# A change to a kernel

A Trainium2 kernel in Tile for eight cores. Each change is traced through the code before it is run; then its result is given, and at the end why.

## The inputs

From the reference program:

~~~python
D_MODEL = 1024
BATCH = 1
SEQ = 128
DEPTH = 1
DEC_BATCH = 1
DEC_SEQ = 2048
PAST_LEN = 128
GRID_W = 64
EPS = 1e-6
A_WIDTH = D_MODEL // 2
A_HEADS = 4
A_DV = A_WIDTH // A_HEADS
A_KWIDTH = A_WIDTH // 2
A_DK = A_KWIDTH // A_HEADS
A_RANK = 16
A_TAU = 16.0
A_CHUNK = 64
B_WIDTH = D_MODEL // 4
B_KSIZE = 31
C_WIDTH = D_MODEL // 4
C_HEADS = 4
C_HEAD_DIM = C_WIDTH // C_HEADS
C_CHUNK = 128
MIX_WIDTH = A_WIDTH + B_WIDTH + C_WIDTH
D_FF = 4 * D_MODEL
N_MOD = 6
IN_SPLITS = (
    A_KWIDTH,
    2 * A_KWIDTH,
    2 * A_KWIDTH + A_WIDTH,
    2 * A_KWIDTH + 2 * A_WIDTH,
    2 * A_KWIDTH + 2 * A_WIDTH + 2 * A_RANK,
    2 * A_KWIDTH + 2 * A_WIDTH + 2 * A_RANK + 2 * B_WIDTH,
)
IN_WIDTH = 2 * A_KWIDTH + 2 * A_WIDTH + 2 * A_RANK + 2 * B_WIDTH + 2 * C_WIDTH
kernel_name = "hybrid_gla_conformer_gmlp_diffusion_step"
_drawn_inputs = setup_float32
def setup_float32(seed: int = 0) -> dict:
    key = jax.random.key(0)
    ks = jax.random.split(key, 32)
    f32 = jnp.float32
    L = DEPTH
    def nrm(k, shape, scale):
        return jax.random.normal(k, shape, f32) * scale
    return {
        "x_prompt": nrm(ks[0], (BATCH, SEQ, D_MODEL), 1.0),
        "x_sample": nrm(ks[1], (DEC_BATCH, DEC_SEQ, D_MODEL), 1.0),
        "c": nrm(ks[2], (DEC_BATCH, D_MODEL), 1.0),
        "state_gla": nrm(ks[3], (DEC_BATCH, DEPTH, 2, A_HEADS, A_DK, A_DV), 1.0),
        "c_ctx": nrm(ks[4], (D_MODEL,), 1.0),
        "w_mod": nrm(ks[5], (L, D_MODEL, N_MOD * D_MODEL), 0.5 * D_MODEL ** -0.5),
        "b_mod": nrm(ks[6], (L, N_MOD * D_MODEL), 0.05),
        "norm1_g": 1.0 + nrm(ks[7], (L, D_MODEL), 0.05),
        "w_in": nrm(ks[8], (L, D_MODEL, IN_WIDTH), D_MODEL ** -0.5),
        "w_a_gate": nrm(ks[9], (L, 2, A_RANK, A_KWIDTH), A_RANK ** -0.5),
        "b_a_gate": nrm(ks[10], (L, 2, A_KWIDTH), 0.5),
        "a_norm_g": 1.0 + nrm(ks[11], (L, A_DV), 0.05),
        "w_dw": nrm(ks[12], (L, B_KSIZE, 1, B_WIDTH), B_KSIZE ** -0.5),
        "b_ln_g": 1.0 + nrm(ks[13], (L, B_WIDTH), 0.05),
        "b_ln_b": nrm(ks[14], (L, B_WIDTH), 0.05),
        "c_ln_g": 1.0 + nrm(ks[15], (L, C_WIDTH), 0.05),
        "c_ln_b": nrm(ks[16], (L, C_WIDTH), 0.05),
        "w_s": nrm(ks[17], (L, C_HEADS, C_CHUNK, C_CHUNK), C_CHUNK ** -0.5),
        "b_s": 1.0 + nrm(ks[18], (L, C_HEADS, C_CHUNK), 0.1),
        "w_out": nrm(ks[19], (L, MIX_WIDTH, D_MODEL), MIX_WIDTH ** -0.5),
        "norm2_g": 1.0 + nrm(ks[20], (L, D_MODEL), 0.05),
        "w_ff1": nrm(ks[21], (L, D_MODEL, D_FF), D_MODEL ** -0.5),
        "w_ff2": nrm(ks[22], (L, D_FF, D_MODEL), D_FF ** -0.5),
        "final_g": 1.0 + nrm(ks[23], (D_MODEL,), 0.05),
    }
def setup_float32(seed=0):
    import zlib
    import numpy as np
    out = dict(_drawn_inputs(seed))
    spreads = {}
    factors = {'state_gla': 8.0,
     'a_norm_g': 6.779,
     'b_ln_g': 8.0,
     'b_ln_b': 8.0,
     'c_ln_g': 8.0,
     'c_ln_b': 8.0,
     'b_s': 5.139,
     'norm2_g': 4.658}
    for name, (base, spread) in spreads.items():
        noise = np.random.default_rng([zlib.crc32(name.encode()), seed]).standard_normal(out[name].shape)
        drawn = base * np.exp(spread * noise) if base else spread * noise
        out[name] = __import__('jax').numpy.asarray(drawn.astype(out[name].dtype))
    for name, factor in factors.items():
        out[name] = (out[name] * factor).astype(out[name].dtype)
    return out
def setup_inputs():
    return {k: jnp.asarray(v).astype(jnp.bfloat16) for k, v in setup_float32(0).items()}
~~~

## The kernel

This version passes the check below. Parts that the changes do not touch are left out, as marked.

~~~python
import concourse.bass as bass
from concourse import mybir
from concourse.replica_groups import get_cc_xor_peer_info
BF = mybir.dt.bfloat16
F32 = mybir.dt.float32
AF = mybir.ActivationFunctionType
ALU = mybir.AluOpType
EPS = 1e-6
NARM = 512
ALL = [list(range(8))]
def input_shard_spec():
    eight = ("core_a", "core_b", "hbm")
# ... lines 13 to 18 left out
def kernel(tc, ins, outs):
    nc = tc.nc
    PE, ACT, DVE, POOL, SP = nc.tensor, nc.scalar, nc.vector, nc.gpsimd, nc.sync
    y_prompt, y_sample, new_state = outs
    W_IN, W_OUT, W_F1 = 0, 41984, 41984 + 16384
    NOSYNC = mybir.DependencyInfo(mybir.DependencyClass.NoSync, mybir.DependencyReason.SCHED_ONLY)
    SYNC = mybir.DependencyInfo(mybir.DependencyClass.Sync, mybir.DependencyReason.DATA)
    def after(later, earlier, why):
        tc.add_manual_dep(later.ins, earlier.ins.name, SYNC, reason=why)
    with (
        tc.tile_pool(name="wp", bufs=1) as wp,
        tc.tile_pool(name="keep", bufs=1) as kp,
        tc.psum_pool(name="ps", bufs=8) as pp,
    ):
        def ps(shape, dtype=F32, name="ps"):
            return pp.tile(shape, dtype, name=name, tag="ps")
# ... lines 35 to 38 left out
        def mt(shape, dtype, name, bufs=None, tag=None):
            tag = tag or name
            return mp.tile(shape, dtype, name=name, tag=tag) if bufs is None else mp.tile(
                shape, dtype, name=name, tag=tag, bufs=bufs)
# ... lines 43 to 47 left out
        mhalf = kt([128, 1], F32, "mhalf")
# ... lines 49 to 51 left out
        gate, trig = [], []
        def load(out, in_):
            d = SP.dma_start(out=out, in_=in_)
            if len(stream) >= DEPTH:
                after(d, stream[-DEPTH], "at most two weight loads in flight")
            elif gate and len(stream):
                after(d, gate[0], "weights behind the first exchange")
            stream.append(d)
        ENG = mybir.EngineType
        order = tc.manual_schedule(engines={ENG.PE, ENG.Activation, ENG.DVE, ENG.SP})
        order.__enter__()
        zt = mt([128, 128], BF, "zt")
        DVE.memset(zt[:], 0.0)
        wg = mt([33, 512], BF, "wg")
# ... lines 66 to 73 stand in the diff
        wmod = ins["w_mod"][0]
        xsrc = ins["x_sample"]
        vkeys = ("c", "c_ctx", "b_mod", "norm1_g", "norm2_g", "final_g", "b_ln_g", "b_ln_b", "a_norm_g", "c_ln_g",
                 "c_ln_b")
        voff, vn_, off = {}, {}, 0
        for key in vkeys:
            voff[key] = off
            n = 1
            for d in ins[key].shape:
# ... lines 83 to 86 left out
        def vload(eng, key):
            src = ins[key]
            full = src[:] if len(src.shape) == 1 else src[:].flatten()
            o = voff[key]
            dst = vst[0][o:o + vn_[key], :] if o < 58 else vst[1][o - 58:o - 58 + vn_[key], :]
            eng.dma_start(out=dst, in_=full.rearrange("(r p) -> r p", p=128))
        ACT.dma_start(out=xs[0][:], in_=xsrc[0, 0:128, :])
        vload(SP, "c")
        vload(SP, "c_ctx")
        nc.scalar.preload_act_table_set("gelu_apprx_tanh_and_others")
# ... lines 97 to 106 stand in the diff
                           pattern=[[-1, 128]], channel_multiplier=1)
        def vec(key, i=0, n=1):
            return vT[:, voff[key] + i:voff[key] + i + n]
        warm = ps([128, 128])
        def keep_warm(n):
            for _ in range(n):
                PE.matmul(warm[:], zt[:], zt[:], start=True, stop=True)
        keep_warm(26)
        vT = kt([128, 83], F32, "vT")
        cps = ps([128, 2], BF)
        PE.transpose(cps[:], vst[0][0:2, :], ident[0:2, 0:2])
        cth = mt([128, 2], F32, "cth")
        ACT.activation(out=cth[:], in_=cps[:], func=AF.Tanh, scale=0.5)
        chalf = mt([128, 2], F32, "chalf")
        DVE.tensor_single_scalar(out=chalf[:], in_=cps[:], scalar=0.5, op=ALU.mult)
        scT = mt([128, 2], BF, "scT")
        DVE.scalar_tensor_tensor(out=scT[:], in0=cth[:], scalar=1.0, in1=chalf[:], op0=ALU.add, op1=ALU.mult)
        keep_warm(5)
        def modmm(wm, nch, warm_at=None):
            mps = ps([128, nch, 2])
            for i in range(nch):
                if i == warm_at:
# ... lines 129 to 139 stand in the diff
                trig.append(cc.last_trigger)
                cc.wait_inc(recv, inc, acquire=[every[:]])
            return every
# ... lines 143 to 149 stand in the diff
            return t
        ss = mt([128, 3, 2], F32, "ss")
        rs = mt([128, 3], F32, "rs")
        dg = []
        def queue(p):
            if trig:
                tc.add_manual_dep(p.ins, trig[-1].ins.name, NOSYNC, reason="in this order")
# ... lines 157 to 185 stand in the diff
                PE.matmul(xhp[i][k // 4][:, k % 4, :], xs[i][:, k * 128:(k + 1) * 128], dg[i][:], start=(k % 4 == 0),
                          stop=True, skip_group_check=True)
        def staged(i, m, copy):
# ... lines 189 to 196 stand in the diff
        normed(1)
        staged(1, 0, ACT.copy)
# ... lines 199 to 206 stand in the diff
                                 in1=vec("norm1_g", 0, 8).unsqueeze(1).to_broadcast([128, 2, 8]))
        win = ins["w_in"][0].rearrange("(k p) n -> p k n", p=128)
        groups = {"lr": (1536, 1568), "k": (256, 512), "v": (512, 1024), "q": (0, 256), "glu": (1568, 2080),
                  "uv": (2080, 2592), "g": (1024, 1536)}
        wi = {}
        o = W_IN
        for g, (a, b) in groups.items():
            kk = 8 if b - a <= 256 else 4
            wi[g] = []
            for h in range(8 // kk):
                t = wp.tile([128, kk, b - a], BF, name=f"wi_{g}{h}", offset=o)
# ... lines 218 to 224 left out
        def W(g, k, a, b):
            kk = wi[g][0].shape[1]
            return wi[g][k // kk][:, k % kk, a:b]
        load_win("lr")
        load_win("k")
        SP.dma_start(out=wg[0:16, 0:256], in_=ins["w_a_gate"][0, 0])
        SP.dma_start(out=wg[16:32, 256:512], in_=ins["w_a_gate"][0, 1])
        SP.dma_start(out=wg[32:33, :], in_=ins["b_a_gate"][:].flatten().rearrange("(o n) -> o n", o=1))
        load_win("v")
        wds = ins["w_dw"][0].rearrange("t o (g c) -> t (o g) c", c=32)
        for t in range(4):
            n = 8 if t < 3 else 7
            SP.dma_start(out=wdr[0:n, :, t, :], in_=wds[t::4])
        wsr = mt([128, 4, 128], BF, "wsr")
        SP.dma_start(out=wsr[:], in_=ins["w_s"][0].rearrange("h p q -> p h q"))
        bsb = mt([128, 2, 128], BF, "bsb")
        for g in range(2):
            SP.dma_start(out=bsb[g * 64:(g + 1) * 64], in_=ins["b_s"][0].rearrange("(ct g) p -> g ct p", g=2)[g]
# ... lines 243 to 249 stand in the diff
        for h in range(2):
            load(wm2[:, 2048 * h:2048 * h + 2048], wmod[:, 2048 + 2048 * h:4096 + 2048 * h])
# ... lines 252 to 265 stand in the diff
            base = W_F1 + j * 16384 if j < 3 else W_IN
            for q in range(4):
                t = wp.tile([128, 8, 256], BF, name=f"f1_{j}{q}", offset=base + q * 4096)
# ... lines 269 to 275 stand in the diff
                           pattern=[[1, 128]], channel_multiplier=-1)
        POOL.affine_select(out=msk[:, 1, :], in_=msk[:, 1, :], compare_op=ALU.is_ge, fill=0.0, base=0,
                           pattern=[[-1, 128]], channel_multiplier=1)
        half = mt([128, 2], BF, "half")
        POOL.memset(half[:], 1.0 / 16)
        POOL.affine_select(out=half[:, 0:1], in_=half[:, 0:1], compare_op=ALU.is_ge, fill=0.0, base=63,
                           pattern=[[0, 1]], channel_multiplier=-1)
        POOL.affine_select(out=half[:, 1:2], in_=half[:, 1:2], compare_op=ALU.is_ge, fill=0.0, base=-64,
                           pattern=[[0, 1]], channel_multiplier=1)
        lrT = mt([33, 384], BF, "lrT")
        POOL.memset(lrT[32:33, :], 1.0)
# ... lines 287 to 296 left out
        xcpad = mt([128, 2, 476], BF, "xcpad")
        POOL.memset(xcpad[:], 0.0)
        sfx = mt([128, 9, 4], F32, "sfx")
        POOL.memset(sfx[:], 1.0)
        cmpt = mt([128, 2, 15], F32, "cmpt")
# ... lines 302 to 334 stand in the diff
            for k in range(8):
# ... lines 336 to 352 stand in the diff
            ACT.activation(out=lx[:], in_=lx[:], func=AF.Exp, scale=-1.0)
            ACT.activation(out=lx[:], in_=lx[:], func=AF.Ln, bias=1.0)
            t = mt([128, 512], BF, f"la{c}")
            DVE.scalar_tensor_tensor(out=t[:], in0=lps[c][:], scalar=0.0, in1=lx[:], op0=ALU.min, op1=ALU.subtract)
            la.append(t)
# ... lines 358 to 364 stand in the diff
            t = mt([128, 512], BF, f"vN{c}")
# ... lines 366 to 372 stand in the diff
        bps = []
        def cumul(c):
            bp = ps([128, 4, 128])
            for zh in range(4):
                PE.matmul(bp[:, zh, :], la[c][:, zh * 128:(zh + 1) * 128], tri[:, zh // 2, :], start=True, stop=True)
            tp = tot[c // 2][:, c % 2]
            for zh in range(4):
                PE.matmul(tp[:, zh, :], la[c][:, zh * 128:(zh + 1) * 128], half[:], start=True, stop=True)
            bps.append(bp)
        kd = []
        def decayed_k(c):
            e = mt([128, 4, 128], BF, f"en{c}", tag=f"en{c % 2}")
# ... lines 385 to 392 stand in the diff
        ACT.activation(out=et[:, 0:2], in_=tot[0][:], func=AF.Exp)
        es = mt([128, 3, 4], F32, "es")
        for z in range(2):
# ... lines 396 to 401 left out
        def ends(c):
            ke = mt([128, 4, 128], BF, "ke", bufs=2)
# ... lines 404 to 407 left out
        def turned(ke, copy):
            kp_ = ps([128, 4, 128], BF)
            for zh in range(4):
                PE.transpose(kp_[:, zh, :], ke[:, zh, :], ident[:])
            kn = mt([128, 4, 128], BF, "kn", bufs=2)
            copy(out=kn[:], in_=kp_[:])
            return kn
        def sums(c, kn):
            kv = ps([128, 4, 128])
            for zh in range(4):
                for g in range(2):
                    h = 2 * (zh % 2) + g
                    PE.matmul(kv[g * 64:g * 64 + 64, zh, :], kn[:, zh, g * 64:g * 64 + 64],
                              vN[c][:, h * 128:(h + 1) * 128], start=True, stop=True)
# ... lines 422 to 440 stand in the diff
        msg = mt([128, 4, 129], BF, "msg")
        DVE.tensor_tensor(out=msg[:, :, 128], in0=D[:, 0, :], in1=D[:, 1, :], op=ALU.mult)
        buf = mt([128, 1536], F32, "buf", tag="xh")
# ... lines 444 to 446 left out
        for z in range(2):
            near, far = z, 1 - z
            ACT.copy(out=A0s[:, 2 * z:2 * z + 2, :], in_=kvs[near][:, 2 * z:2 * z + 2, :])
            for zh in range(2 * z, 2 * z + 2):
                DVE.scalar_tensor_tensor(out=msg[:, zh, 0:128], in0=A0s[:, zh, :], scalar=et[:, far, zh, 1 - z:2 - z],
                                         in1=kvs[far][:, zh, :], op0=ALU.mult, op1=ALU.add)
        evs = mt([128, 8, 516], BF, "evs")
        with tc.collective(replica_groups=ALL, shared_outs=[evs[:]], sems=1) as cc:
            (recv,) = cc.sems
            inc = cc.remote_dma_broadcast_einops(evs[:], msg[:].rearrange("p a b -> p (a b)"), remote_sem=recv,
                                                 repeat="R p f -> S p R f")
            cc.wait_inc(recv, inc, acquire=[evs[:]])
        mod32 = mt([128, 32], BF, "mod32")
        DVE.tensor_tensor(out=mod32[:], in0=ident[:, 0:32], in1=ident[:, 32:64], op=ALU.add)
        for g in range(2, 4):
            DVE.tensor_tensor(out=mod32[:], in0=mod32[:], in1=ident[:, 32 * g:32 * g + 32], op=ALU.add)
        cwp = ps([128, 8, 8])
        for g in range(8):
            PE.matmul(cwp[:, g, :], wdr[:, g].rearrange("q t c -> q (t c)"), ident[0:8, 0:8], start=True, stop=True)
        cw = mt([128, 8, 8], BF, "cw")
        DVE.tensor_single_scalar(out=cw[:], in_=cwp[:], scalar=0.5, op=ALU.mult)
        dgw = wp.tile([128, 8, 8, 32], BF, name="dgw", offset=W_F1 + 2 * 16384)
# ... lines 469 to 477 stand in the diff
            DVE.tensor_copy(out=es[:, 2, zz], in_=et[:, 2, zz, 1 - z])
        decayed_k(2)
        ke2 = ends(2)
        qd = []
        for c in range(3):
            ep = mt([128, 4, 128], BF, "ep", bufs=2)
# ... lines 484 to 486 left out
            tq = mt([128, 4, n], BF, f"qd{c}")
            for z in range(2):
                e = ep[:, 2 * z:2 * z + 2, bass.ds(pid * 16, 16)] if c == 2 else ep[:, 2 * z:2 * z + 2, :]
                DVE.tensor_tensor(out=tq[:, 2 * z:2 * z + 2, :], in0=e, in1=qT[:, :, q0:q0 + n], op=ALU.mult)
            qd.append(tq)
        eD = mt([128, 4], F32, "eD")
# ... lines 493 to 533 stand in the diff
        cen_d = mt([128, 128], BF, "cen_d")
        DVE.tensor_tensor(out=cen_d[:], in0=ident[:], in1=cen_o[:], op=ALU.add)
        wsT = mt([128, 4, 128], BF, "wsT", tag="wg")
        tp = ps([128, 4, 128], BF)
        for h in range(4):
            PE.transpose(tp[:, h, :], wsr[:, h, :], ident[:])
        ACT.copy(out=wsT[:], in_=tp[:])
        xT = kt([128, 8, 272], BF, "xT")
        raws = [ps([128, 4, 256], BF) for _ in range(2)]
# ... lines 543 to 545 left out
        DVE.tensor_copy(out=xT[:, 0:4, 16:272], in_=raws[0][:])
        ACT.copy(out=xT[:, 4:8, 16:272], in_=raws[1][:])
        rsw = ps([128, 2, 128])
        for ct in range(2):
# ... lines 550 to 552 left out
        for ct in range(2):
# ... lines 554 to 556 left out
        DVE.tensor_copy(out=wso[:], in_=wsT[:, :, bass.ds(pid * 16, 16)])
        bso = mt([128, 2, 16], F32, "bso")
        DVE.tensor_copy(out=bso[:], in_=bsf[:, :, bass.ds(pid * 16, 16)])
        kv2 = sums(2, kn2)
        Ap = mt([128, 4, 128], BF, "Ap", tag="en1")
        ACT.copy(out=Ap[:], in_=kv2[:])
# ... lines 563 to 567 left out
        DVE.tensor_copy(out=msko[:], in_=msk[:, :, bass.ds(pid * 16, 16)])
        am = [[None, None] for _ in range(3)]
        for c in range(3):
            n = 16 if c == 2 else 128
            m = msko if c == 2 else msk
            aps = [ps([128, 4, n]) for g in range(2)]
            for zh in range(4):
                for g in range(2):
                    sl = slice(g * 64, g * 64 + 64)
                    PE.matmul(aps[g][:, zh, :], kd[c][sl, zh, :], qd[c][sl, zh, :], start=True, stop=True)
            for g in range(2):
                t = mt([128, 4, n], BF, f"am{c}{g}", tag=(("la0", "la1"), ("la2", "en0"), (None, None))[c][g])
                am[c][g] = t
                DVE.tensor_tensor(out=t[:].rearrange("p (z h) n -> p z h n", z=2),
                                  in0=aps[g][:].rearrange("p (z h) n -> p z h n", z=2),
                                  in1=m[:].unsqueeze(2).to_broadcast([128, 2, 2, n]), op=ALU.mult)
# ... lines 584 to 595 stand in the diff
        mcore = mt([128, 2, 8], F32, "mcore")
        DVE.tensor_copy(out=mcore[:], in_=cmpt[:, :, bass.ds(7 - pid, 8)])
        Wt = mt([128, 9, 4], F32, "Wt")
        Dm = mt([128, 8, 4], F32, "Dm")
        ed = evs[:].rearrange("p r (a b) -> p r a b", b=129)
        for z in range(2):
            zz = slice(2 * z, 2 * z + 2)
            mb = mcore[:, z, :].unsqueeze(2).to_broadcast([128, 8, 2])
            DVE.scalar_tensor_tensor(out=Dm[:, :, zz], in0=ed[:, :, zz, 128], scalar=-1.0, in1=mb, op0=ALU.add,
                                     op1=ALU.mult)
        DVE.tensor_single_scalar(out=Dm[:], in_=Dm[:], scalar=1.0, op=ALU.add)
# ... lines 607 to 611 left out
        DVE.tensor_tensor(out=Wt[:, 8, 0:2], in0=sfx[:, 0, 0:2], in1=Dm[:, 0, 0:2], op=ALU.mult)
        DVE.tensor_tensor(out=Wt[:, 8, 2:4], in0=sfx[:, 7, 2:4], in1=Dm[:, 7, 2:4], op=ALU.mult)
# ... lines 614 to 618 left out
        for j in range(9):
            if j < 4:
                dj = wp.tile([128, 4, 128], BF, name=f"dj{j}", offset=W_F1 + 2 * 16384 + 11648 + j * 1024)
            else:
                dj = mt([128, 4, 128], BF, f"dj{j}", bufs=2, tag=("ke", "ke", "kn", "kn", "ep")[j - 4])
            if j in (2, 5, 8):
                POOL.tensor_tensor(out=dj[:], in0=ident[:].unsqueeze(1).to_broadcast([128, 4, 128]),
                                   in1=Wt[:, j, :].unsqueeze(2).to_broadcast([128, 4, 128]), op=ALU.mult)
            elif j in (4, 6, 7):
                for zh in range(4):
                    ACT.mul(out=dj[:, zh, :], in_=ident[:], mul=Wt[:, j, zh:zh + 1])
            else:
# ... lines 631 to 659 stand in the diff
            yp = ps([128, 5, 64])
            for q in range(8):
                for g in range(4):
                    xr = xim[:, 4 * ct + g, 0:470].rearrange("p (r s) -> p r s", s=94)[:, :, 4 * q:4 * q + 64]
                    PE.matmul(yp[32 * g:32 * g + 32], dgw[:, 4 * ct + g, q, :], xr, start=(q == 0), stop=(q == 7))
            ypf = yp[:].rearrange("p a b -> p (a b)")
            ACT.copy(out=ybf[:, ct, 16:272], in_=ypf[:, 0:256])
# ... lines 667 to 672 stand in the diff
            POOL.tensor_tensor(out=ub[:, ct, 16:272].rearrange("p (c n) -> p c n", c=2),
                               in0=uT[:, ct, 16:272].rearrange("p (c n) -> p c n", c=2),
                               in1=bsf[:, ct, :].unsqueeze(1).to_broadcast([128, 2, 128]), op=ALU.mult)
        Sb = spare[:, 1536:2048].rearrange("p (z v) -> p z v", z=4)
        def entering(z):
            Sp = ps([128, 2, 128])
            for hp in range(2):
                for j in range(9):
                    zh = 2 * z + hp
                    src = ed[:, j, zh, 0:128] if j < 8 else s0[:, zh, :]
                    PE.matmul(Sp[:, hp, :], djs[j][:, zh, :], src, start=(j == 0), stop=(j == 8))
# ... lines 684 to 687 left out
        for ct in range(2):
# ... lines 689 to 695 left out
        def roots(n, sq, ones, name):
            v = ps([128, n, 3])
            for i in range(n):
                for o, (a, u) in enumerate(COL):
                    sqs_ = sq(i)
                    for t, x in enumerate(sqs_):
                        PE.matmul(v[:, i, o:o + 1], x[:, a:a + 128], ones[:, 0:1],
                                  start=(i == 0 and o == 0 and t == 0), stop=(t == len(sqs_) - 1),
                                  skip_group_check=True)
            r = mt([128, n, 3], F32, f"rc{name}")
            DVE.tensor_single_scalar(out=r[:], in_=v[:], scalar=EPS, op=ALU.add)
            rb = mt([128, n, 3], BF, f"rb{name}")
            POOL.tensor_tensor(out=rb[:].rearrange("p a b -> p (a b)"), in0=r[:].rearrange("p a b -> p (a b)"),
                               in1=mhalf[:].to_broadcast([128, 3 * n]), op=ALU.pow)
            return rb
        def spread(rb, i):
            p = ps([128, 272])
            for o, (a, u) in enumerate(COL):
# ... lines 714 to 719 stand in the diff
        for w in range(2):
            DVE.scalar_tensor_tensor(out=A2[:, w, :], in0=m2[:, w, 16:24], scalar=1.0, in1=vec("norm2_g", 0, 8),
                                     op0=ALU.add, op1=ALU.mult)
        for c in range(3):
# ... lines 724 to 726 left out
            sv = ps([128, 2, n])
            svb = mt([128, 2, n], BF, f"svb{n}", bufs=2)
# ... lines 729 to 748 left out
        def outputs_across(hp, ops):
            for c in range(2):
                for z in (1 - c, c):
                    zh = 2 * z + hp
# ... lines 753 to 773 left out
        def w_out(n, ks):
# ... lines 775 to 791 left out
        DVE.tensor_single_scalar(out=hgb[:], in_=vec("b_ln_g", 0, 4), scalar=0.5, op=ALU.mult)
        tz = mt([128, 2, 272], BF, "tz", tag="qT")
        zhs = []
        for ct in range(2):
# ... lines 796 to 800 left out
        for ct in range(2):
            ACT.activation(out=tz[:, ct, :], in_=zhs[ct][:], func=AF.Tanh, bias=hgb[:, 2 + ct:3 + ct])
        nc.scalar.preload_act_table_set("natural_log_exp_and_others")
        w_out(1, (6,))
        rb1 = headroots(1)
        w_out(1, (7,))
        for ct in range(2):
            DVE.tensor_scalar(out=zhs[ct][:], in0=zhs[ct][:], scalar1=hgb[:, 2 + ct:3 + ct], scalar2=None, op0=ALU.add)
        heads(0, rb0)
        for ct in range(2):
            DVE.scalar_tensor_tensor(out=mixT[:, 4 + ct, :], in0=tz[:, ct, :], scalar=1.0, in1=zhs[ct][:], op0=ALU.add,
                                     op1=ALU.mult)
# ... lines 813 to 819 stand in the diff
        load_f1(1)
        load_f1(2)
        load_f1(3)
        mixer.__exit__(None, None, None)
        with tc.tile_pool(name="late", bufs=1, reuse_waits="tile") as lp_:
            def lt(shape, dtype, name, bufs=None, tag=None):
                tag = tag or name
                return lp_.tile(shape, dtype, name=name, tag=tag) if bufs is None else lp_.tile(
                    shape, dtype, name=name, tag=tag, bufs=bufs)
# ... lines 829 to 841 left out
            def ff1(n, j):
# ... lines 843 to 845 left out
                c0 = (j % 2) * 128
# ... lines 847 to 851 left out
            def residual(n):
# ... lines 853 to 855 left out
                for i in range(8):
                    p = wops[n, i // m][:, i % m, :]
                    if n == 0 and i % m == 0:
                        i1 = min(i + m, 8)
# ... lines 860 to 877 left out
            def norm2(n, rs2):
                a0, b0 = GRP[n]
                for k in range(8):
                    xn = lt([128, b0 - a0], F32, "xn", bufs=4)
                    DVE.tensor_tensor(out=xn[:], in0=x1T[:, k, a0:b0], in1=rs2[:], op=ALU.mult)
                    for w, a, b in SEG[n]:
                        o, sc, sh = h2T[n][:, k, a - a0:b - a0], A2[:, w, k:k + 1], m2[:, w, 8 + k:9 + k]
# ... lines 885 to 919 left out
            last = tc.collective(replica_groups=ALL, shared_outs=[e[:, 1:8] for e in evY.values()], sems=8)
            cc = last.__enter__()
            slots = iter(cc.sems)
            stores = []
            def gather(sends):
                sent = [(next(slots),) + t for t in sends]
                done = next(slots)
                for arm in tc.SwitchCoreId([ENG.Pool], n=NARM):
# ... lines 928 to 930 left out
                    if rank:
                        to = route(rank)
                        for recv, e, y, (c0, c1) in sent:
                            cc.remote_dma(e[:, rank, c0:c1], y[:, c0:c1], remote_sem=recv, pid=to.peer_pid,
                                          routing_id=to.peer_routing_id, dma_engine_mask=to.peer_dma_mask,
                                          local_sem=done)
                        cc.wait_inc(done, len(sent) * bin(to.peer_dma_mask).count("1"),
                                    acquire_for_writing=[y for _, _, y, _ in sent], block_collective=True)
                    else:
                        cc.wait_entry_barrier(synchronizes=[e[:, 1:8] for _, e, _, _ in sent])
                        inc = sum(bin(route(r).peer_dma_mask).count("1") for r in range(1, 8))
                        for recv, e, y, (c0, c1) in sent:
                            cc.wait_inc(recv, inc, acquire=[e[:, 1:8, c0:c1]])
# ... lines 944 to 1006 left out
~~~

## The check

Each version is built for the chip and then run in the instruction-level simulator with its race detector on. The run must end, and the outputs must be finite and agree with the reference within bounds. A version can fail by a data race, a semaphore race, a deadlock, NaN or inf, wrong values, a read of memory that it has not written, or a refusal by the build. The simulator fills memory that was never written with NaN and refuses most reads of bytes that still belong to an earlier tile. Tile gives a tile its slot at its first write; tiles of one tag take their slots in the order in which the code first writes them, while other ready work may be reordered; a deadlock over slots is found when the kernel is built.

## Change 1, to the kernel above

~~~diff
--- before.py
+++ after.py
@@ -66,8 +66,7 @@
         DVE.memset(wg[:], 0.0)
         wdr = mt([8, 8, 4, 32], BF, "wdr")
         DVE.memset(wdr[:], 0.0)
-        xs = [mt([128, 1024], BF, f"x{i}") for i in range(3)]
-        xo = mt([16, 1024], BF, "xo")
+        xs = [mt([46 if i == 2 else 128, 1024], BF, f"x{i}") for i in range(3)]
         vst = [mt([58, 128], BF, "vst0"), mt([25, 128], BF, "vst1")]
         wm1 = mt([128, 2048], BF, "wm1")
         wm2 = wp.tile([128, 4096], BF, name="wm2", offset=W_F1 + 16384)
@@ -97,10 +96,11 @@
         for h in range(2):
             SP.dma_start(out=wm1[:, 1024 * h:1024 * h + 1024], in_=wmod[:, 1024 * h:1024 * h + 1024])
         SP.dma_start(out=xs[1][:], in_=xsrc[0, 128:256, :])
-        SP.dma_start(out=xs[2][:], in_=ins["x_prompt"][0])
+        pid = nc.partition_id()
+        for r, (start, n) in zip((0, 16, 31), ((pid * 16, 16), ((pid + 7) % 8 * 16 + 1, 15), ((pid + 1) % 8 * 16, 15))):
+            SP.dma_start(out=xs[2][r:r + n], in_=ins["x_prompt"][0, bass.ds(start, n), :])
         for key in vkeys[2:4]:
             vload(SP, key)
-        pid = nc.partition_id()
         ident = kt([128, 128], BF, "ident")
         POOL.memset(ident[:], 1.0)
         POOL.affine_select(out=ident[:], in_=ident[:], compare_op=ALU.is_equal, fill=0.0, base=0,
@@ -129,11 +129,8 @@
                     keep_warm(6)
                 PE.matmul(mps[:, i, :], wm[:, i * 128:(i + 1) * 128], scT[:], start=True, stop=True)
             return mps
-        def modx(mps, nch, name):
-            mine = mt([128, 2 * nch], BF, "mine" + name)
-            gate.append(DVE.tensor_copy(out=mine[:], in_=mps[:].rearrange("p i w -> p (i w)")))
-            every = mt([128, 8, 2 * nch], BF, "every1", tag="evs") if name == "1" else wp.tile(
-                [128, 8, 2 * nch], BF, name="every2", offset=W_F1 + 16384 + 8192)
+        def modx(mps, nch, mine, every):
+            gate.append(DVE.tensor_copy(out=mine[:, 0:2 * nch], in_=mps[:].rearrange("p i w -> p (i w)")))
             with tc.collective(replica_groups=ALL, shared_outs=[every[:]], sems=1) as cc:
                 (recv,) = cc.sems
                 inc = cc.remote_dma_broadcast_einops(every[:], mine[:], remote_sem=recv, repeat="R p f -> S p R f")
@@ -143,7 +140,8 @@
         def modT(every, nch, base, name):
             total = ps([128, nch, 2])
             for r in range(8):
-                PE.matmul(total[:].rearrange("p i w -> p (i w)"), ident[:], every[:, r, :], start=(r == 0), stop=(r == 7))
+                PE.matmul(total[:].rearrange("p i w -> p (i w)"), ident[:], every[:, r, 0:2 * nch], start=(r == 0),
+                          stop=(r == 7))
             t = kt([128, 2, nch], F32, "mod" + name)
             DVE.tensor_tensor(out=t[:], in0=total[:].rearrange("p i w -> p w i"), op=ALU.add,
                               in1=vec("b_mod", base, nch).unsqueeze(1).to_broadcast([128, 2, nch]))
@@ -157,29 +155,32 @@
             trig.append(p)
         def squares(i):
             for h, sl in enumerate((slice(0, 512), slice(512, 1024))):
-                junk = mt([128, 512], BF, "junk", bufs=2, tag="lx")
+                n = xs[i].shape[0]
+                junk = mt([n, 512], BF, "junk", bufs=2, tag="lx")
                 if h:
                     DVE.tensor_tensor_reduce(out=junk[:], in0=xs[i][:, sl], in1=xs[i][:, sl], scale=1.0 / 1024,
-                                             scalar=EPS, op0=ALU.mult, op1=ALU.add, accum_out=ss[:, i, 1:2])
+                                             scalar=EPS, op0=ALU.mult, op1=ALU.add, accum_out=ss[0:n, i, 1:2])
                 else:
                     ACT.activation(out=junk[:], in_=xs[i][:, sl], func=AF.Square, scale=1.0 / 32,
-                                   accum_out=ss[:, i, 0:1])
+                                   accum_out=ss[0:n, i, 0:1])
         def rms(i):
-            queue(POOL.tensor_tensor(out=ss[:, i, 0:1], in0=ss[:, i, 0:1], in1=ss[:, i, 1:2], op=ALU.add))
-            queue(POOL.tensor_tensor(out=rs[:, i:i + 1], in0=ss[:, i, 0:1], in1=mhalf[:], op=ALU.pow))
+            n = xs[i].shape[0]
+            queue(POOL.tensor_tensor(out=ss[0:n, i, 0:1], in0=ss[0:n, i, 0:1], in1=ss[0:n, i, 1:2], op=ALU.add))
+            queue(POOL.tensor_tensor(out=rs[0:n, i:i + 1], in0=ss[0:n, i, 0:1], in1=mhalf[0:n, :], op=ALU.pow))
         def diag(i, eng=DVE):
-            d = mt([128, 128], BF, f"dg{i}")
-            eng.tensor_scalar(out=d[:], in0=ident[:], scalar1=rs[:, i:i + 1], scalar2=None, op0=ALU.mult)
+            n = xs[i].shape[0]
+            d = mt([n, n], BF, f"dg{i}")
+            eng.tensor_scalar(out=d[:], in0=ident[0:n, 0:n], scalar1=rs[0:n, i:i + 1], scalar2=None, op0=ALU.mult)
             dg.append(d)
         squares(0)
         mps1 = modmm(wm1, 16, 8)
-        ev1 = modx(mps1, 16, "1")
+        ev1 = modx(mps1, 16, mt([128, 32], BF, "mine1"), mt([128, 8, 32], BF, "every1", tag="evs"))
         keep_warm(12)
         rms(0)
         squares(1)
         rms(1)
         diag(0)
-        xh = mt([128, 8, 384], BF, "xh")
+        xh = mt([128, 8, 256], BF, "xh")
         xhp = [[ps([128, 4, 128]) for _ in range(2)] for _ in range(2)]
         def normed(i):
             for k in range(8):
@@ -189,8 +190,6 @@
             copy(out=xh[:, 4 * m:4 * m + 4, i * 128:i * 128 + 128], in_=xhp[i][m][:])
         normed(0)
         keep_warm(4)
-        squares(2)
-        rms(2)
         diag(1)
         staged(0, 0, ACT.copy)
         staged(0, 1, DVE.tensor_copy)
@@ -199,8 +198,10 @@
         staged(1, 1, ACT.copy)
         vps0 = ps([128, 58], BF)
         PE.transpose(vps0[:], vst[0][:], ident[0:58, 0:58])
+        DVE.tensor_copy(out=vT[:, 0:58], in_=vps0[:])
+        squares(2)
+        rms(2)
         diag(2)
-        DVE.tensor_copy(out=vT[:, 0:58], in_=vps0[:])
         m1 = modT(ev1, 16, 0, "1")
         A1 = kt([128, 2, 8], F32, "A1")
         DVE.scalar_tensor_tensor(out=A1[:], in0=m1[:, :, 8:16], scalar=1.0, op0=ALU.add, op1=ALU.mult,
@@ -243,7 +244,6 @@
                          .partition_broadcast(64))
         for key in vkeys[4:]:
             vload(SP, key)
-        SP.dma_start(out=xo[:], in_=ins["x_prompt"][0, bass.ds(pid * 16, 16), :])
         load_win("q")
         load_win("glu")
         load_win("uv")
@@ -252,14 +252,7 @@
         load_win("g")
         s0 = mt([128, 4, 128], BF, "s0")
         sg = ins["state_gla"][0, 0].rearrange("z (hp g) d v -> z hp g d v", g=2)
-        for z in range(2):
-            for hp in range(2):
-                SP.dma_start(out=s0[:, z * 2 + hp, :], in_=sg[z, hp].rearrange("g d v -> (g d) v"))
         wo = []
-        for q in range(4):
-            t = wp.tile([128, 2, 1024], BF, name=f"wo{q}", offset=W_OUT + q * 4096)
-            load(t[:], ins["w_out"][0].rearrange("(k p) n -> p k n", p=128)[:, 2 * q:2 * q + 2, :])
-            wo.append(t)
         f1 = []
         f1s = ins["w_ff1"][0].rearrange("(k p) n -> p k n", p=128)
         def load_f1(j):
@@ -269,7 +262,15 @@
                 c0 = j * 1024 + q * 256
                 load(t[:], f1s[:, :, c0:c0 + 256])
                 f1.append(t)
-        load_f1(0)
+        def load_rest():
+            for z in range(2):
+                for hp in range(2):
+                    SP.dma_start(out=s0[:, z * 2 + hp, :], in_=sg[z, hp].rearrange("g d v -> (g d) v"))
+            for q in range(4):
+                t = wp.tile([128, 2, 1024], BF, name=f"wo{q}", offset=W_OUT + q * 4096)
+                load(t[:], ins["w_out"][0].rearrange("(k p) n -> p k n", p=128)[:, 2 * q:2 * q + 2, :])
+                wo.append(t)
+            load_f1(0)
         msk = mt([128, 2, 128], BF, "msk")
         POOL.memset(msk[:], 1.0)
         POOL.affine_select(out=msk[:, 0, :], in_=msk[:, 0, :], compare_op=ALU.is_ge, fill=0.0, base=0,
@@ -302,33 +303,41 @@
         POOL.memset(cmpt[:], 0.0)
         POOL.memset(cmpt[:, 0, 0:7], 1.0)
         POOL.memset(cmpt[:, 1, 8:15], 1.0)
-        xhp.append([ps([128, 4, 128]) for _ in range(2)])
-        normed(2)
-        keep_warm(8)
-        hTf = mt([128, 8, 445], BF, "hT")
-        POOL.memset(hTf[:, :, 430:445], 0.0)
-        hT = hTf[:, :, 30:430]
+        xhq = ps([128, 8, 46])
         for k in range(8):
-            if k == 1:
-                DVE.tensor_copy(out=xh[:, 6:8, 256:384], in_=xhp[2][1][:, 2:4, :])
-            (POOL if k == 7 else DVE).tensor_scalar(out=hT[:, k, 16:272], in0=xh[:, k, 0:256],
-                              scalar1=A1[:, 0, k:k + 1], scalar2=m1[:, 0, k:k + 1], op0=ALU.mult, op1=ALU.add)
-            if k >= 6:
-                POOL.tensor_scalar(out=hT[:, k, 272:400], in0=xh[:, k, 256:384], scalar1=A1[:, 1, k:k + 1],
-                                   scalar2=m1[:, 1, k:k + 1], op0=ALU.mult, op1=ALU.add)
+            PE.matmul(xhq[:, k, :], xs[2][:, k * 128:(k + 1) * 128], dg[2][:], start=(k == 0), stop=True,
+                      skip_group_check=True)
+        keep_warm(14)
+        hT = mt([128, 8, 302], BF, "hT")
+        for k in range(8):
+            if k in (2, 5):
+                ACT.activation(out=hT[:, k, 16:272], in_=xh[:, k, :], func=AF.Identity, scale=A1[:, 0, k:k + 1],
+                               bias=m1[:, 0, k:k + 1])
             else:
-                ACT.activation(out=hT[:, k, 272:400], in_=xhp[2][k // 4][:, k % 4, :], func=AF.Identity,
-                               scale=A1[:, 1, k:k + 1], bias=m1[:, 1, k:k + 1])
+                (POOL if k == 7 else DVE).tensor_scalar(out=hT[:, k, 16:272], in0=xh[:, k, :],
+                                                        scalar1=A1[:, 0, k:k + 1], scalar2=m1[:, 0, k:k + 1],
+                                                        op0=ALU.mult, op1=ALU.add)
+        xpt = mt([128, 8, 46], F32, "xpt")
+        DVE.tensor_tensor(out=xpt[:], in0=xhq[:], in1=A1[:, 1, :].unsqueeze(2).to_broadcast([128, 8, 46]), op=ALU.mult)
+        DVE.tensor_tensor(out=hT[:, :, 0:16], in0=xpt[:, :, 0:16],
+                          in1=m1[:, 1, 0:8].unsqueeze(2).to_broadcast([128, 8, 16]), op=ALU.add)
         half32 = mt([128, 2], F32, "half32")
         DVE.tensor_copy(out=half32[:], in_=half[:])
         tri = mt([128, 2, 128], BF, "tri")
         for z in range(2):
             DVE.tensor_scalar(out=tri[:, z, :], in0=msk[:, z, :], scalar1=1.0 / 16, scalar2=half32[:, z:z + 1],
                               op0=ALU.mult, op1=ALU.subtract)
-        def zT(grp, c0, n=128, a=16, b=400):
-            p = ps([n, b - a])
+        def zT(grp, c0, n=128, b=272):
+            p = ps([n, b])
             for k in range(8):
-                PE.matmul(p[:], W(grp, k, c0, c0 + n), hTf[:, k, a + 30:b + 30], start=(k == 0), stop=(k == 7))
+                PE.matmul(p[:], W(grp, k, c0, c0 + n), hT[:, k, 0:b], start=(k == 0), stop=(k == 7))
+            return p
+        def zown(grp, c0, n):
+            p = ps([128, n, 16])
+            for i in range(n):
+                for k in range(8):
+                    PE.matmul(p[:, i, :], W(grp, k, c0 + i * 128, c0 + i * 128 + 128), hT[:, k, 0:16], start=(k == 0),
+                              stop=(k == 7))
             return p
         def zN(grp, c, a, b):
             p = ps([128, b - a])
@@ -336,17 +345,25 @@
                 PE.matmul(p[:], hT[:, k, 16 + c * 128:16 + (c + 1) * 128], W(grp, k, a, b), start=(k == 0),
                           stop=(k == 7))
             return p
-        plr = zT("lr", 0, 32)
+        plr = ps([32, 272])
+        for a, b in ((16, 272), (0, 16)):
+            for k in range(8):
+                PE.matmul(plr[:, a:b], W("lr", k, 0, 32), hT[:, k, a:b], start=(k == 0), stop=(k == 7))
         pk0 = zT("k", 0)
-        ACT.copy(out=lrT[0:32, :], in_=plr[:])
+        ACT.copy(out=lrT[0:32, 0:256], in_=plr[:, 16:272])
+        msg0 = mt([128, 7, 16], BF, "msg0")
+        POOL.memset(msg0[:, 6, :], 0.0)
+        ACT.copy(out=msg0[0:32, 6, :], in_=plr[:, 0:16])
         nc.scalar.preload_act_table_set("natural_log_exp_and_others")
-        kT = mt([128, 2, 384], BF, "kT")
+        kT = mt([128, 2, 272], BF, "kT")
         DVE.tensor_copy(out=kT[:, 0, :], in_=pk0[:])
         lps, la = [], []
-        for c in range(3):
+        def logits(c):
             lp = ps([128, 512])
             PE.matmul(lp[:], lrT[:, c * 128:(c + 1) * 128], wg[:], start=True, stop=True)
             lps.append(lp)
+        logits(0)
+        logits(1)
         def log_gate(c):
             lx = mt([128, 512], F32, "lx", bufs=2)
             ACT.activation(out=lx[:], in_=lps[c][:], func=AF.Abs)
@@ -358,7 +375,17 @@
         log_gate(0)
         pk1 = zT("k", 128)
         DVE.tensor_copy(out=kT[:, 1, :], in_=pk1[:])
+        DVE.tensor_copy(out=msg0[:, 0:2, :], in_=kT[:, :, 0:16])
         log_gate(1)
+        pvo = zown("v", 0, 4)
+        DVE.tensor_copy(out=msg0[:, 2:6, :], in_=pvo[:])
+        ev0 = mt([128, 8, 7, 16], BF, "ev0")
+        with tc.collective(replica_groups=ALL, shared_outs=[ev0[:]], sems=1) as cc:
+            (recv,) = cc.sems
+            inc = cc.remote_dma_broadcast_einops(ev0[:].rearrange("p r f t -> p r (f t)"),
+                                                 msg0[:].rearrange("p f t -> p (f t)"), remote_sem=recv,
+                                                 repeat="R p f -> S p R f")
+            cc.wait_inc(recv, inc, acquire=[ev0[:]])
         vN = []
         def vload_(c):
             p = zN("v", c, 0, 512)
@@ -366,7 +393,6 @@
             DVE.tensor_copy(out=t[:], in_=p[:])
             vN.append(t)
         vload_(0)
-        log_gate(2)
         vload_(1)
         et = mt([128, 3, 4, 2], F32, "et")
         tot = [ps([128, 2, 4, 2]), None]
@@ -385,8 +411,11 @@
             ACT.activation(out=e[:], in_=bps[c][:], func=AF.Exp, scale=-1.0)
             tk = mt([128, 4, 128], BF, f"kd{c}")
             for z in range(2):
-                DVE.tensor_tensor(out=tk[:, 2 * z:2 * z + 2, :], in0=e[:, 2 * z:2 * z + 2, :],
-                                  in1=kT[:, :, c * 128:(c + 1) * 128], op=ALU.mult)
+                o, e_ = tk[:, 2 * z:2 * z + 2, :], e[:, 2 * z:2 * z + 2, :]
+                if c == 2:
+                    o, e_ = (t.rearrange("p z (r t) -> p z r t", r=8) for t in (o, e_))
+                DVE.tensor_tensor(out=o, in0=e_, op=ALU.mult, in1=kT[:, :, 16 + c * 128:144 + c * 128] if c < 2 else
+                                  ev0[:, :, 0:2, :].rearrange("p r f t -> p f r t"))
             kd.append(tk)
         cumul(0)
         cumul(1)
@@ -422,19 +451,20 @@
             return kv
         ke0 = ends(0)
         ke1 = ends(1)
-        vload_(2)
+        qT = mt([128, 2, 272], BF, "qT")
+        for hp in range(2):
+            p = zT("q", hp * 128)
+            ACT.mul(out=qT[:, hp, :], in_=p[:], mul=0.125)
         kn0 = turned(ke0, ACT.copy)
         kn1 = turned(ke1, DVE.tensor_copy)
-        tot[1] = ps([128, 1, 4, 2])
-        cumul(2)
-        qT = mt([128, 2, 272], BF, "qT")
-        DVE.tensor_copy(out=hTf[:, :, 30:46], in_=hTf[:, :, bass.ds(302 + pid * 16, 16)])
         hm = mt([128, 2], F32, "hm")
         DVE.tensor_copy(out=hm[:, 0:1], in_=cmpt[:, 1, bass.ds(7 + pid, 1)])
         DVE.tensor_copy(out=hm[:, 1:2], in_=cmpt[:, 0, bass.ds(pid, 1)])
+        POOL.tensor_tensor(out=xpt[:, :, 16:46], in0=xpt[:, :, 16:46],
+                           in1=m1[:, 1, 0:8].unsqueeze(2).to_broadcast([128, 8, 30]), op=ALU.add)
         for h in range(2):
-            DVE.tensor_scalar(out=hTf[:, :, 15 * h:15 * h + 15], in0=hTf[:, :, bass.ds(287 + 31 * h + pid * 16, 15)],
-                              scalar1=hm[:, h:h + 1], scalar2=None, op0=ALU.mult)
+            POOL.tensor_scalar(out=hT[:, :, 272 + 15 * h:287 + 15 * h], in0=xpt[:, :, 16 + 15 * h:31 + 15 * h],
+                               scalar1=hm[:, h:h + 1], scalar2=None, op0=ALU.mult)
         D = mt([128, 2, 4], F32, "D")
         for c in range(2):
             DVE.tensor_tensor(out=D[:, c, :], in0=et[:, c, :, 0], in1=et[:, c, :, 1], op=ALU.mult)
@@ -469,9 +499,19 @@
         for g in range(8):
             POOL.tensor_tensor(out=dgw[:, g], in0=mod32[:].unsqueeze(1).to_broadcast([128, 8, 32]),
                                in1=cw[:, g].unsqueeze(2).to_broadcast([128, 8, 32]), op=ALU.mult)
-        for hp in range(2):
-            p = zT("q", hp * 128, 128, 0, 272)
-            ACT.mul(out=qT[:, hp, :], in_=p[:], mul=0.125)
+        DVE.tensor_copy(out=lrT[0:32, 256:384].rearrange("p (r t) -> p r t", r=8), in_=ev0[0:32, :, 6, :])
+        logits(2)
+        vtp = ps([128, 4, 128], BF)
+        vTp = mt([128, 4, 128], BF, "vTp")
+        POOL.tensor_copy(out=vTp[:].rearrange("p h (r t) -> p r h t", r=8), in_=ev0[:, :, 2:6, :])
+        for h in range(4):
+            PE.transpose(vtp[:, h, :], vTp[:, h, :], ident[:])
+        log_gate(2)
+        vN.append(mt([128, 512], BF, "vN2"))
+        DVE.tensor_copy(out=vN[2][:], in_=vtp[:].rearrange("p h c -> p (h c)"))
+        pbs = [zT("glu", 256, 128, 302)]
+        tot[1] = ps([128, 1, 4, 2])
+        cumul(2)
         ACT.activation(out=et[:, 2:3], in_=tot[1][:], func=AF.Exp)
         for z in range(2):
             zz = slice(2 * z, 2 * z + 2)
@@ -493,41 +533,40 @@
         for z in range(2):
             zz = slice(2 * z, 2 * z + 2)
             DVE.tensor_tensor(out=eD[:, zz], in0=D[:, z, zz], in1=et[:, 1 - z, zz, z], op=ALU.mult)
-        qs, late_q = [], []
+        qs = []
         for c in range(2):
             t = spare[:, 512 * c + 512:512 * c + 1024].rearrange("p (z n) -> p z n", z=4)
             for zh in range(4):
                 z = zh // 2
                 sc = et[:, z, zh, z:z + 1] if c == z else eD[:, zh:zh + 1]
-                p = POOL.tensor_scalar(out=t[:, zh, :], in0=qd[c][:, zh, :], scalar1=sc, scalar2=None, op0=ALU.mult)
-                if c == 1:
-                    late_q.append(p)
+                POOL.tensor_scalar(out=t[:, zh, :], in0=qd[c][:, zh, :], scalar1=sc, scalar2=None, op0=ALU.mult)
             qs.append(t)
         nc.scalar.preload_act_table_set("gelu_apprx_tanh_and_others")
         ths = []
         for ct in range(2):
-            pb = zT("glu", 256 + ct * 128, 128, -30, 272)
+            if ct:
+                pbs.append(zT("glu", 384, 128, 302))
+            pb = pbs[ct]
             th = mt([128, 302], BF, "th", bufs=2)
             ACT.activation(out=th[:], in_=pb[:], func=AF.Tanh, scale=0.5)
             ths.append(th)
         kn2 = turned(ke2, ACT.copy)
         for ct in range(2):
             th = ths[ct]
-            pa = zT("glu", ct * 128, 128, -30, 272)
+            pa = zT("glu", ct * 128, 128, 302)
             rowsv = xcpad[:, ct, 0:470].rearrange("p (r s) -> p r s", s=94)[:, 0:4, 15:79]
             sides = xcpad[:, ct, 376:438].rearrange("p (h s) -> p h s", s=31)[:, :, 0:15]
-            for o, a, b in ((rowsv, 46, 302), (sides, 0, 30), (xcpad[:, ct, 391:407], 30, 46)):
+            for o, a, b in ((rowsv, 16, 272), (sides, 272, 302), (xcpad[:, ct, 391:407], 0, 16)):
                 i0, i1 = th[:, a:b], pa[:, a:b]
                 if b - a > 16:
-                    i0, i1 = (t.rearrange("p (r s) -> p r s", s=64 if a else 15) for t in (i0, i1))
+                    i0, i1 = (t.rearrange("p (r s) -> p r s", s=64 if a == 16 else 15) for t in (i0, i1))
                 DVE.scalar_tensor_tensor(out=o, in0=i0, scalar=1.0, in1=i1, op0=ALU.add, op1=ALU.mult)
         xim = wp.tile([128, 8, 472], BF, name="xim", offset=W_F1 + 2 * 16384 + 4096)
         xcd = nc.dram_tensor("xcd", (8, 32, 476), BF)
-        POOL.dma_start(out=xcd[:].rearrange("(a g) c l -> (g c) a l", a=2), in_=xcpad[:])
+        SP.dma_start(out=xcd[:].rearrange("(a g) c l -> (g c) a l", a=2), in_=xcpad[:])
         for t in range(4):
-            d = POOL.dma_start(out=xim[t * 32:(t + 1) * 32], in_=xcd[:, :, t:t + 472].rearrange("g c l -> c g l"))
-        for p in late_q:
-            tc.add_manual_dep(p.ins, d.ins.name, NOSYNC, reason="behind the convolution's rows")
+            SP.dma_start(out=xim[t * 32:(t + 1) * 32], in_=xcd[:, :, t:t + 472].rearrange("g c l -> c g l"))
+        load_rest()
         vps1 = ps([128, 25], BF)
         PE.transpose(vps1[:], vst[1][:], ident[0:25, 0:25])
         DVE.tensor_copy(out=vT[:, 58:83], in_=vps1[:])
@@ -584,12 +623,15 @@
         vga = buf[:, 0:768].rearrange("p (c w) -> p c w", c=3)
         vgs = [vga[:, c, :] for c in range(3)]
         mv = mt([128, 3, 2], F32, "mv")
-        for c in range(3):
+        mine2 = mt([128, 96], BF, "mine2")
+        pvg = zown("uv", 256, 2)
+        ACT.activation(out=mine2[:, 64:96].rearrange("p (c t) -> p c t", c=2), in_=pvg[:], func=AF.Gelu_apprx_tanh)
+        for c in range(2):
             p = zN("uv", c, 256, 512)
             ACT.activation(out=vgs[c], in_=p[:], func=AF.Gelu_apprx_tanh)
         uT = mt([128, 2, 272], BF, "uT")
         for ct in range(2):
-            p = zT("uv", ct * 128, 128, 0, 272)
+            p = zT("uv", ct * 128)
             ACT.activation(out=uT[:, ct, :], in_=p[:], func=AF.Gelu_apprx_tanh)
         ub = mt([128, 2, 272], BF, "ub")
         ug = mt([128, 2, 272], BF, "ug", tag="kT")
@@ -631,29 +673,36 @@
                 DVE.tensor_tensor(out=dj[:], in0=ident[:].unsqueeze(1).to_broadcast([128, 4, 128]),
                                   in1=Wt[:, j, :].unsqueeze(2).to_broadcast([128, 4, 128]), op=ALU.mult)
             djs.append(dj)
-        ev2 = modx(modmm(wm2, 32), 32, "2")
-        for c in range(3):
+        ev2 = modx(modmm(wm2, 32), 32, mine2,
+                   wp.tile([128, 8, 96], BF, name="every2", offset=W_F1 + 16384 + 8192))
+        rv = mt([128, 3], F32, "rv")
+        def moments(c):
             st = mt([128, 6], F32, "st", bufs=2)
             DVE.bn_stats(out=st[:], in_=vgs[c])
             DVE.bn_aggr(out=mv[:, c, :], in_=st[:])
-        rv = mt([128, 3], F32, "rv")
-        DVE.tensor_single_scalar(out=rv[:], in_=mv[:, :, 1], scalar=EPS, op=ALU.add)
-        POOL.tensor_tensor(out=rv[:], in0=rv[:], in1=mhalf[:].to_broadcast([128, 3]), op=ALU.pow)
+        def rv_of(a, b):
+            DVE.tensor_single_scalar(out=rv[:, a:b], in_=mv[:, a:b, 1], scalar=EPS, op=ALU.add)
+            POOL.tensor_tensor(out=rv[:, a:b], in0=rv[:, a:b], in1=mhalf[:].to_broadcast([128, b - a]), op=ALU.pow)
+        moments(0)
+        moments(1)
+        rv_of(0, 2)
         han = mt([128, 1], F32, "han")
         DVE.tensor_single_scalar(out=han[:], in_=vec("a_norm_g"), scalar=0.5, op=ALU.mult)
         G = mt([128, 4, 272], BF, "G")
         for h in range(4):
-            p = zT("g", h * 128, 128, 0, 272)
+            p = zT("g", h * 128)
             th = mt([128, 272], BF, "th", bufs=2)
             ACT.activation(out=th[:], in_=p[:], func=AF.Tanh, scale=0.5)
             DVE.scalar_tensor_tensor(out=G[:, h, :], in0=th[:], scalar=1.0, in1=p[:], op0=ALU.add, op1=ALU.mult)
             DVE.tensor_scalar(out=G[:, h, :], in0=G[:, h, :], scalar1=han[:], scalar2=None, op0=ALU.mult)
         vns = []
-        for c in range(3):
+        def vnorm(c):
             vn = mt([128, 256], BF, f"vn{c}")
             DVE.tensor_scalar(out=vn[:], in0=vgs[c], scalar1=mv[:, c, 0:1], scalar2=rv[:, c:c + 1],
                               op0=ALU.subtract, op1=ALU.mult)
             vns.append(vn)
+        vnorm(0)
+        vnorm(1)
         mixT = kt([128, 8, 272], BF, "mixT")
         ybf = mt([128, 2, 272], BF, "ybf")
         def conv(ct):
@@ -667,6 +716,15 @@
             ACT.copy(out=ybf[:, ct, 0:16], in_=ypf[:, 256:272])
         conv(0)
         conv(1)
+        vgp = ps([128, 2, 128], BF)
+        vgT = mt([128, 2, 128], BF, "vgT")
+        DVE.tensor_copy(out=vgT[:].rearrange("p c (r t) -> p r c t", r=8),
+                        in_=ev2[:, :, 64:96].rearrange("p r (c t) -> p r c t", c=2))
+        for ct in range(2):
+            PE.transpose(vgp[:, ct, :], vgT[:, ct, :], ident[:])
+        DVE.tensor_copy(out=vgs[2], in_=vgp[:].rearrange("p c n -> p (c n)"))
+        moments(2)
+        rv_of(2, 3)
         for ct in range(2):
             POOL.tensor_scalar(out=ug[:, ct, :], in0=uT[:, ct, :], scalar1=vec("c_ln_g", ct), scalar2=None, op0=ALU.mult)
             POOL.tensor_tensor(out=ub[:, ct, 0:16], in0=uT[:, ct, 0:16], in1=bso[:, ct, :], op=ALU.mult)
@@ -714,6 +772,7 @@
                 PE.matmul(p[:, a + u:a + 128], rb[:, i, o:o + 1].to_broadcast([128, 128]), ident[:, u:128], start=True,
                           stop=True)
             return p
+        vnorm(2)
         rbv = roots(1, lambda i: [sqc[:, ct, :] for ct in range(2)], ones_c, "v")
         m2 = modT(ev2, 32, 16, "2")
         A2 = kt([128, 2, 8], F32, "A2")
@@ -813,7 +872,7 @@
         w_out(0, (6, 7))
         tpo = ps([128, 8, 16], BF)
         for k in range(8):
-            PE.transpose(tpo[:, k, :], xo[:, k * 128:(k + 1) * 128], ident[0:16, 0:16])
+            PE.transpose(tpo[:, k, :], xs[2][0:16, k * 128:(k + 1) * 128], ident[0:16, 0:16])
         w_out(1, (0, 1))
         heads(1, rb1)
         DVE.tensor_copy(out=xT[:, :, 0:16], in_=tpo[:])
~~~

### Trace

1. Hunks in order.
 - `xs[2]` becomes [46,1024] and `xo` goes. Three SP loads fill rows 0:16, 16:31 and 31:46, and `pid` moves up.
 - `modx` takes `mine` and `every` as arguments; `modT` reads `every[:, r, 0:2 * nch]`.
 - `squares`, `rms` and `diag` take the row count n; `xh` shrinks to 256 columns; the calls for i=2 move later.
 - SP loads of `s0`, `wo` and `f1` block 0 move into `load_rest`, called after the `xim` loads.
 - `xhq` and `xpt` are new; `hT` is [128,8,302]; `zT` changes signature; `zown` is new.
 - `msg0`, `ev0` and one more collective carry lr, k and v of the prompt.
 - `decayed_k(2)`, `logits(2)` and `vN[2]` read `ev0`; the q product moves up; halo columns come from POOL.
 - The first glu gate product is issued early; the `xcd` copies go from POOL to SP.
 - `mine2` and `every2` grow to 96 columns for vg; `vgs[2]` comes from `ev2`; moments and norms split 2 + 1.
 - `tpo` reads `xs[2][0:16]`.

2. Prompt rows. The starts are `pid * 16`, `(pid + 7) % 8 * 16 + 1` and `(pid + 1) % 8 * 16`. For pid 0: 0..15, 113..127, 16..30. For pid 3: 48..63, 33..47, 64..78. For pid 7: 112..127, 97..111, 0..14. All lie below 128, and 16+15+15=46 rows are written. The wrong neighbours at pid 0 and 7 must be zeroed. `hm[:, 0:1]` takes `cmpt[:,1,7+pid]`, which is 0 at index 7 and 1 from 8. `hm[:, 1:2]` takes `cmpt[:,0,pid]`, which is 1 for 0..6 and 0 at 7. The edge cases are masked.

3. Normalisation of the 46 rows. `squares(2)` writes both columns of `ss[0:46, 2]`, `rms` writes `rs[0:46,2]`, and `diag` uses `ident[0:46,0:46]`. No row above 46 is read. The matmul is lhsT [46,128] and rhs [46,46], with output [128,46]. Operands start at partition 0.

4. Is `xhq` sound with `start=(k == 0)`? It is 8*46*4 = 1472 bytes, one bank. As the Trainium skill's PSUM page states, first_mm clears the written bits of the whole bank over the written quadrants. k=0 clears and writes columns 0..45; k=1 finds 46..91 clear and overwrites; k=7 writes 322..367 likewise. No column is added twice.

5. `hT` coverage. Columns 16:272 are written for k=0..7 (ACT at 2 and 5, POOL at 7, DVE for the rest). Columns 0:16 are `xpt` plus `m1[:, 1, 0:8]`, with scale `A1[:, 1, :]`. Columns 272:287 and 287:302 come from `xpt` 16:31 and 31:46 after POOL adds the shift. The only readers of 272:302 are the glu calls with b=302, which follow the writes in the code. The convolution takes 16:272 as four rows of 64, 272:302 as two runs of 15, and 0:16 as the own run. `s=64 if a == 16 else 15` gives both splits correctly, and previous-then-next matches `sides` at 376 and 407.

6. `zown` and `plr`: can a later start destroy an earlier group in the same bank? Each i runs k=0..7 to its stop before the next i starts, and `plr` ends columns 16:272 before 0:16. The clear removes bits, not data, so finished sums stay readable.

7. `msg0`. POOL zeroes row 6, ACT then writes partitions 0:32 of it; DVE writes 0:2 from `kT[:, :, 0:16]` and 2:6 from `pvo`. All 112 columns are written before the send. The broadcast pairs [128,112] with [128,8,112], and `wait_inc(recv, inc, acquire=[ev0[:]])` precedes the readers. It has its own semaphore from `cc.sems`.

8. Readers of `ev0`. `lrT[0:32,256:384]` is split (r t), so token 16r+t comes from rank r; row 32 is already 1.0. `vTp` is written as p r h t, transposed per h, and copied to `vN[2]` as h*128+c, the layout `sums` reads. In `decayed_k(2)` the three operands are [128,2,8,16] with the same order. For c=1 the `kT` slice is 144:272, inside 272.

9. Does the earlier gate product fill PSUM? The pool has 8 banks. Near `cumul(2)` the tiles that may be live are `bps[0]` and `bps[1]` (their later readers are not printed), `pbs[0]`, `tot[1]` and the new `bp`. `lps[2]` is read by `log_gate(2)`, `vtp` by the copy to `vN[2]`, both before. That is five, perhaps six with `warm`. The second gate product and `kp_` come after `et` and the qd loop free others. No wait on a later instruction of the same queue is seen.

10. SP order. The `xcd` write waits for `xcpad`, hence for glu weights, which `load_win("glu")` issued earlier. `load_win("g")` also precedes. Behind the block stand only `s0`, `wo` and f1 block 0, read by `entering`, `w_out` and `ff1`, all later. No cycle through SP arises.

11. `xcd` is DRAM, written by one SP DMA and read by four. The Trainium skill's DMA page says the same queue does not order a DMA that reads what an earlier one wrote; a completion wait is required. The instructions name one tensor, `xcd`, and the stated semaphore generation covers read-after-write; the engine move does not alter the names. Whether a plain `dram_tensor` is tracked is not shown directly, so a small doubt remains. Dropping the `late_q` edges removes a mere queue preference, since they are NOSYNC.

12. `every2`: 8*96*2 = 1536 bytes at W_F1+24576, ending at W_F1+26112. `wm2` ends at 24576 and `dgw` begins at 32768. Block 1 of f1 covers those bytes but is loaded at the end, after `modT(ev2)` and the `vgT` copy. `mine2` gets 0:64 from DVE and 64:96 from ACT before the send.

13. `vgs[2]`: `vgT` is filled by rank and token, and two transposes give [token, ct*128+channel]. `moments(2)`, `rv_of(2,3)` and `vnorm(2)` follow in order, and `vns` is appended 0, 1, 2 before the sv loop. bf16 rounding of the exchanged values is small.

14. Reused slots. `buf` in `xh`'s slot needs 6144 bytes, as the old `xh` had. `ug` fits the new `kT` (1088 bytes); `wsT` takes `wg`'s slot after `logits(2)` in the code. `xs[2]` now lives until `tpo`; no printed tile carries tag x2, and unprinted lines are not judged.

15. Space. Added: `ev0` 1792, `msg0` 224, `vTp` 1024, `vgT` 512, `xpt` 1472, `mine2` 64, together 5088. Removed: `xo` 2048, `hT` 2288, `kT` 448, `dg2` about 160, together 4944. Net growth is about 150 bytes; the total cannot be formed.

16. Operand rules. POOL's new operands are `xpt`, `m1`, `hm`, `hT`, `vTp`, `ev0` and `msg0`, all SBUF. Each DVE instruction has at most one PSUM input. Matmul widths are at most 512, and PSUM writes are F32 or bf16 transposes.

17. Weighing. No printed line yields a certain fault. The riskiest new access is the strided read of `ev0` for lr, v and k, closed by `cc.wait_inc(recv, inc, acquire=[ev0[:]])`. Remaining doubts are the small space growth, the longer life of `xs[2]` and the `%` expression in a slice start. The forecast is a pass.

Verdict before the run: it passes the check (chance of passing: 75 in 100).

### Result

The version passed the check.

## Why change 1 passed

A near version read memory that it had not written, or went out of bounds:

~~~text
concourse.bass_interp.WorkerFailure: Worker process crashed during simulation: 6 (exit code 1)
Worker 6 raised RuntimeError: Attempt to read data for sbuf tensor msg0_441 (id: 68) accessed memory that's partially uninitialized
~~~

From that version to this one:

~~~diff
--- before.py
+++ after.py
@@ -352,7 +352,7 @@
         pk0 = zT("k", 0)
         ACT.copy(out=lrT[0:32, 0:256], in_=plr[:, 16:272])
-        msg0 = mt([128, 9, 16], BF, "msg0")
-        POOL.memset(msg0[:, 8, :], 0.0)
-        ACT.copy(out=msg0[0:32, 8, :], in_=plr[:, 0:16])
+        msg0 = mt([128, 7, 16], BF, "msg0")
+        POOL.memset(msg0[:, 6, :], 0.0)
+        ACT.copy(out=msg0[0:32, 6, :], in_=plr[:, 0:16])
         nc.scalar.preload_act_table_set("natural_log_exp_and_others")
         kT = mt([128, 2, 272], BF, "kT")
@@ -380,5 +380,5 @@
         pvo = zown("v", 0, 4)
         DVE.tensor_copy(out=msg0[:, 2:6, :], in_=pvo[:])
-        ev0 = mt([128, 8, 9, 16], BF, "ev0")
+        ev0 = mt([128, 8, 7, 16], BF, "ev0")
         with tc.collective(replica_groups=ALL, shared_outs=[ev0[:]], sems=1) as cc:
             (recv,) = cc.sems
@@ -500,5 +500,5 @@
             POOL.tensor_tensor(out=dgw[:, g], in0=mod32[:].unsqueeze(1).to_broadcast([128, 8, 32]),
                                in1=cw[:, g].unsqueeze(2).to_broadcast([128, 8, 32]), op=ALU.mult)
-        DVE.tensor_copy(out=lrT[0:32, 256:384].rearrange("p (r t) -> p r t", r=8), in_=ev0[0:32, :, 8, :])
+        DVE.tensor_copy(out=lrT[0:32, 256:384].rearrange("p (r t) -> p r t", r=8), in_=ev0[0:32, :, 6, :])
         logits(2)
         vtp = ps([128, 4, 128], BF)
~~~

The place where the near version broke is the new message. A broadcast with `repeat=` is a push, so each core reads its own source whole when it sends: here `msg0[:].rearrange("p f t -> p (f t)")` sends every row of `msg0`, not only the rows some receiver uses. The code therefore has to write all of them first. Rows 0 and 1 come from `kT[:, :, 0:16]`, rows 2 to 5 from `pvo`, and row 6 from `POOL.memset(msg0[:, 6, :], 0.0)` plus `ACT.copy(out=msg0[0:32, 6, :], in_=plr[:, 0:16])`. That is 2 + 4 + 1 = 7 rows, the full `[128, 7, 16]`. The memset matters too, because the copy fills only partitions 0 to 31 while the send takes 128.

The near version declared `[128, 9, 16]` and put the gate row at 8. Rows 6 and 7, 32 of its 144 columns, had no writer, yet the same send read them. Its message names the tensor, `msg0_441`, and calls the memory "partially uninitialized". No consumer reads rows 6 or 7 of `ev0`, so only the send exposes the gap. The rule comes from the check and the message; the rows come from the code.

The trace in hindsight. Step 7 decided it: it listed the four writes, made by three engines, counted "All 112 columns", and placed them before the send; 7 × 16 gives 112. No step's conclusion proves false here, though the "only" in step 10 leaves out f1 blocks 1 to 3, which `load` also issues on SP later in the code. Step 17 ranked the `ev0` read after `cc.wait_inc` as riskiest, while the near version broke on the source side that step 7 had closed. Steps 9 and 14 rested partly on left-out lines: the remaining readers of `bps`, and other tiles with tag x2. The result settles, for the simulator, the doubts left open in steps 11, 15 and 17: the `xcd` copies raise no race, the space suffices, and the `%` slice start builds. Chip behaviour is not run.

To carry over. When a change packs several fields into one buffer that is sent whole, add up the rows and partitions each writer covers and compare them with the declared shape, even for rows no receiver uses.
